# A change to a kernel

A Trainium2 kernel in raw Bass. Each change is traced through the code before it is run; then its result is given, and at the end why.

## The inputs

From the reference program:

~~~python
D_MODEL = 1024
BATCH = 1
SEQ = 2048
DEPTH = 1
D_LRU = D_MODEL // 2
D_CM = D_MODEL - D_LRU
D_MIX = D_LRU + D_CM
LRU_HEADS = 8
LRU_HEAD_DIM = D_LRU // LRU_HEADS
CM_GROUPS = 8
CONV_SHORT = 4
CONV_LONG = 31
LRU_C = 8.0
D_FF = ((8 * D_MODEL + 3 * 256 - 1) // (3 * 256)) * 256
D_IN = 2 * D_LRU + 2 * D_CM
EPS = 1e-6
kernel_name = "hymba_style_rglru_conformer_hybrid"
_drawn_inputs = setup_inputs
def setup_inputs(seed: int = 0) -> dict:
    key = jax.random.key(seed)
    ks = jax.random.split(key, 24)
    f32 = jnp.float32
    def nrm(k, shape, fan_in, scale=1.0):
        return jax.random.normal(k, shape, f32) * (scale * fan_in ** -0.5)
    def gain(k, shape):
        return 1.0 + 0.05 * jax.random.normal(k, shape, f32)
    def bias(k, shape):
        return 0.02 * jax.random.normal(k, shape, f32)
    u = jax.random.uniform(ks[9], (DEPTH, D_LRU), f32, 0.9, 0.999)
    a0 = u ** (1.0 / LRU_C)
    lru_lambda = jnp.log(a0) - jnp.log1p(-a0)
    return {
        "x": jax.random.normal(ks[0], (BATCH, SEQ, D_MODEL), f32),
        "norm_mix": gain(ks[1], (DEPTH, D_MODEL)),
        "w_in": nrm(ks[2], (DEPTH, D_MODEL, D_IN), D_MODEL),
        "conv4_w": nrm(ks[3], (DEPTH, CONV_SHORT, D_LRU), CONV_SHORT),
        "conv4_b": bias(ks[4], (DEPTH, D_LRU)),
        "gate_a_w": nrm(ks[5], (DEPTH, LRU_HEADS, LRU_HEAD_DIM, LRU_HEAD_DIM), LRU_HEAD_DIM),
        "gate_a_b": bias(ks[6], (DEPTH, D_LRU)),
        "gate_x_w": nrm(ks[7], (DEPTH, LRU_HEADS, LRU_HEAD_DIM, LRU_HEAD_DIM), LRU_HEAD_DIM),
        "gate_x_b": bias(ks[8], (DEPTH, D_LRU)),
        "lru_lambda": lru_lambda,
        "dw31_w": nrm(ks[10], (DEPTH, CONV_LONG, D_CM), CONV_LONG),
        "dw31_b": bias(ks[11], (DEPTH, D_CM)),
        "cm_ln_g": gain(ks[12], (DEPTH, D_CM)),
        "cm_ln_b": bias(ks[13], (DEPTH, D_CM)),
        "out_norm_lru": gain(ks[14], (DEPTH, D_LRU)),
        "out_norm_cm": gain(ks[15], (DEPTH, D_CM)),
        "w_out": nrm(ks[16], (DEPTH, D_MIX, D_MODEL), D_MIX, 0.5),
        "norm_ffn": gain(ks[17], (DEPTH, D_MODEL)),
        "w_gate": nrm(ks[18], (DEPTH, D_MODEL, D_FF), D_MODEL),
        "w_up": nrm(ks[19], (DEPTH, D_MODEL, D_FF), D_MODEL),
        "w_down": nrm(ks[20], (DEPTH, D_FF, D_MODEL), D_FF, 0.5),
        "norm_final": gain(ks[21], (D_MODEL,)),
    }
def setup_inputs(seed=0):
    import zlib
    import numpy as np
    out = dict(_drawn_inputs(seed))
    spreads = {}
    factors = {'gate_a_b': 8.0,
     'gate_x_b': 8.0,
     'dw31_b': 4.316,
     'cm_ln_g': 2.988,
     'cm_ln_b': 8.0,
     'out_norm_lru': 4.092,
     'out_norm_cm': 3.473,
     'norm_ffn': 3.088}
    for name, (base, spread) in spreads.items():
        noise = np.random.default_rng([zlib.crc32(name.encode()), seed]).standard_normal(out[name].shape)
        drawn = base * np.exp(spread * noise) if base else spread * noise
        out[name] = __import__('jax').numpy.asarray(drawn.astype(out[name].dtype))
    for name, factor in factors.items():
        out[name] = (out[name] * factor).astype(out[name].dtype)
    return out
~~~

## The kernel

This version passes the check below. Parts that the changes do not touch are left out, as marked.

~~~python
from contextlib import ExitStack
import concourse.bass as bass
from concourse import mybir
ALU = mybir.AluOpType
ACT = mybir.ActivationFunctionType
F32 = mybir.dt.float32
F32R = mybir.dt.float32r
BF16 = mybir.dt.bfloat16
P = 128
TILE = 512
KIB = 1024
EPS = 1e-6
LRU_C = 8.0
SCRATCH = 1024
def hybrid_block(nc, x, norm_mix, w_in, conv4_w, conv4_b, gate_a_w, gate_a_b, gate_x_w, gate_x_b,
                 lru_lambda, dw31_w, dw31_b, cm_ln_g, cm_ln_b, out_norm_lru, out_norm_cm,
                 w_out, norm_ffn, w_gate, w_up, w_down, norm_final, out):
    S, D = x.shape[1], x.shape[2]
    CH = conv4_b.shape[1]
    NJ = CH // P
    KD = D // P
    KH = KD // 2
    F = w_gate.shape[2]
    TAPS4, TAPS31 = conv4_w.shape[1], dw31_w.shape[1]
    HALF = 2 * TILE
# ... lines 26 to 28 left out
    TPH = HALF // P
    UNITS = NH * NJ
    PPAIRS = 2 * UNITS
    FI = F // P // 2
    WOQ = KD // 2
# ... lines 34 to 38 left out
    w_in_r = w_in.rearrange("a (k p) n -> p (a k) n", p=P)
# ... lines 40 to 46 left out
    R_BA, R_BX, R_LAM, R_LNG, R_LNB, R_ONL, R_ONC = range(R_C4B + 1, R_C4B + 8)
    NR = R_ONC + 1
# ... lines 49 to 54 left out
    with ExitStack() as ctx:
# ... lines 56 to 58 left out
        def sem(name):
            return ctx.enter_context(nc.semaphore(name))
        h_hi = at("h_hi", [P, KD, HALF], F32R, 0)
        h_lo = at("h_lo", [P, KD, HALF], F32R, 32 * KIB)
# ... lines 63 to 89 left out
        w_hi = [at(f"w_hi{s}", [P, 2, KD, P], F32R, (64 + 16 * s) * KIB) for s in range(2)]
        w_lo = [at(f"w_lo{s}", [P, 2, KD, P], F32R, (72 + 16 * s) * KIB) for s in range(2)]
# ... lines 92 to 98 left out
        w_raw = [at(f"w_raw{s}", [P, 2, KD, P], F32, o * KIB) for s, o in enumerate((128, 136, 200, 208))]
# ... lines 100 to 108 left out
        xt = [at(f"xt{s}", [P, D], F32, o * KIB) for s, o in enumerate((168, 172, 176, 160, 164, 200, 208, 212))]
# ... lines 110 to 127 left out
        ident = small("ident", P)
# ... lines 129 to 144 left out
        par_rows = hn[0]
# ... lines 146 to 153 left out
        SPP = len(CHUNKS)
# ... lines 155 to 173 left out
        ps = [ctx.enter_context(nc.psum_tensor(f"ps{b}", [P, TILE], F32)) for b in range(4)]
        acc = ctx.enter_context(nc.psum_tensor("acc", [P, HALF], F32))
        ps += [acc[:, 0:TILE], acc[:, TILE:HALF]]
        ps += [ctx.enter_context(nc.psum_tensor(f"ps{b}", [P, TILE], F32)) for b in (6, 7)]
        ps = [b[:, :] for b in ps]
        f32 = lambda ap: ap.bitcast(F32)
        s_par = sem("par_loaded")
# ... lines 181 to 183 left out
        s_part = sem("par_transposed")
# ... lines 185 to 192 left out
        s_hhi = sem("h_hi_ready")
        s_hlo = sem("h_lo_ready")
        s_aux_done = [sem(f"aux_done{b}") for b in range(2)]
        s_rr = sem("r_ready")
        s_w = [sem(f"w_loaded{s}") for s in range(2)]
        s_whi = sem("w_hi_ready")
        s_wlo = sem("w_lo_ready")
# ... lines 200 to 281 left out
        s_ost = sem("out_stored")
        MH = 2 * FI
# ... lines 284 to 301 stand in the diff
        TURN_FIRST = {(0, 1, 5): 0, (1, 0, 3): 1, (1, 0, 7): 2, (1, 1, 3): 3}
# ... lines 303 to 308 stand in the diff
        A_LO_DVE = {(0, 2): 1, (0, 3): 2, (0, 4): 3, (0, 5): 4}
        A_LO_DVE.update({(1, n): 5 + n for n in range(7)})
# ... lines 311 to 314 left out
        def xb(g):
            return g if g < 5 else g - 5 if g < TPH else (0, 1, 2, 5, 6, 7, 0, 1)[g - TPH]
        def x_loaded(g):
            b = xb(g)
            if b >= 3:
                return ((s_xr[2], 16), (s_xr[3], 16), (s_xr[0], 32), (s_xr[1], 16), (s_xr[0], 32))[b - 3]
            return s_x[b], 16 * sum(xb(o) == b for o in range(g + 1))
        def aux_x(g):
            return g if g < TPH else g + NS * (NJ - 1)
# ... lines 324 to 330 stand in the diff
            return w % 2 + 2 * (w // TPH) if w > 1 else 4 + w
        def from_sbuf(w):
            m = w // (TILE // P)
            first = w % (TILE // P)
            return m, nd[m][:, :, first * P:(first + 1) * P]
# ... lines 336 to 344 stand in the diff
        block = ctx.enter_context(nc.Block())
        @block.sync
        def _(sp_):
            def load_pair_from(q, a, b):
                sp_.dma_start(w_raw[q % 2][:, 0], a).then_inc(s_w[q % 2], 16)
                sp_.dma_start(w_raw[q % 2][:, 1], b).then_inc(s_w[q % 2], 16)
            def load_pair(q):
# ... lines 352 to 358 stand in the diff
                users = [o for o in range(g) if xb(o) == xb(g)]
                if users:
                    sp_.wait_ge(s_aux_done[1], aux_x(users[-1]) + 1)
                sp_.dma_start(xt[xb(g)][:, :], xr[g]).then_inc(x_loaded(g)[0], 16)
# ... lines 363 to 369 left out
                sp_.dma_start(y_scr[j, :, h * HALF:(h + 1) * HALF], gel[u % 2][:, :]).then_inc(s_yst[u % 2], 16)
            load_x(0)
# ... lines 372 to 380 stand in the diff
            for src, r, n in rows:
# ... lines 382 to 387 stand in the diff
                for b in range(P // HD):
                    sp_.dma_start(gw_raw[b * HD:(b + 1) * HD, :, g, b * HD:(b + 1) * HD],
                                  w[0].rearrange("(j b) i o -> b i j o", b=P // HD)[b]).then_inc(s_gw, 16)
            def load_norm(m):
                cols = slice(m * TILE, (m + 1) * TILE)
                sp_.dma_start(nd[m][:, :, :], d_scr[:, :, cols].rearrange("j p s -> p j s")).then_inc(s_nld[m], 16)
                sp_.dma_start(ny[m][:, :, :], y_scr[:, :, cols].rearrange("j p s -> p j s")).then_inc(s_nld[m], 16)
            def store_swish(m):
                cols = slice(m * TILE, (m + 1) * TILE)
                sp_.wait_ge(s_ysw, NJ * (m + 1))
                sp_.dma_start(d_scr[:, :, cols].rearrange("j p s -> p j s"), nd[m][:, :, :]).then_inc(s_yswst[m], 16)
            def units_stored(n):
                for s in range(2):
                    sp_.wait_ge(s_dst[s], 16 * n // 2)
# ... lines 402 to 408 stand in the diff
            def load_raw(q):
                if q < PPAIRS:
                    load_pair(q)
                elif q < PPAIRS + WOQ:
                    load_w_out(q - PPAIRS)
            def load_y(w):
                if w >= 2:
                    sp_.wait_ge(s_ylo, w - 1)
                cols = slice(w * P, (w + 1) * P)
                if w in DIRECT:
                    for half in (slice(0, NJ // 2), slice(NJ // 2, NJ)):
                        sp_.dma_start(y_raw[yb(w)][:, half], y_scr[half, :, cols].rearrange("j p s -> p j s")
                                      ).then_inc(s_yl[w % 2], 16)
                    return
                sp_.dma_start(y_raw[yb(w)][:, 0:NJ], y_scr[:, :, cols].rearrange("j p s -> p j s")).then_inc(s_yl[w % 2], 16)
                sp_.dma_start(y_raw[yb(w)][:, NJ:KD], d_scr[:, :, cols].rearrange("j p s -> p j s")).then_inc(s_yl[w % 2], 16)
# ... lines 425 to 438 left out
            def load_matrix(m, i=None):
# ... lines 440 to 442 left out
                if i is None:
                    cols = [slice(m // 2 % FI * 2 * P + n * P, m // 2 % FI * 2 * P + (n + 1) * P) for n in range(2)]
                else:
                    cols = [bass.ds(i * (2 * P) + n * P, P) for n in range(2)]
                for n, (k, c) in enumerate(((hi, 0), (lo, 0), (hi, 1), (lo, 1))):
                    sp_.dma_start(m_raw[b][:, n], source[:, k, cols[c]]).then_inc(s_mraw[b], 16)
            load_raw(2)
            load_raw(3)
            for u in range(UNITS):
# ... lines 452 to 459 left out
                elif u == UNITS - 1:
# ... lines 461 to 463 left out
                    sp_.wait_ge(s_pair[3], PPAIRS - 1)
# ... lines 465 to 478 left out
                if u == NJ:
                    units_stored(NJ)
                    sp_.wait_ge(s_aux_done[1], aux_x(NT - 1) + 1)
                    load_norm(0)
            sp_.wait_ge(s_rm1, 1)
            load_w_out(3)
# ... lines 485 to 491 stand in the diff
            store_y(UNITS - 2)
# ... lines 493 to 500 left out
            for w in range(NT):
# ... lines 502 to 524 left out
                if w == LOAD_AT:
                    for n in range(2):
                        sp_.wait_ge(s_h2st[n], 16 * TPH // 2)
                    sp_.wait_ge(s_out[3], TPH)
# ... lines 529 to 646 left out
        def _(pool):
            g = nc.gpsimd
            g.memset(gw_raw[:, :, :, :], 0.0).then_inc(s_init, 1)
            g.memset(ident[:, :], 0.0).then_inc(s_init, 1)
            g.memset(mean_w[:, :], 1.0 / CH).then_inc(s_init, 1)
# ... lines 652 to 655 left out
            g.memset(glu[1][:, 0:PAD31], 0.0).then_inc(s_init, 1)
            pool.wait_ge(s_init, 8)
# ... lines 658 to 674 stand in the diff
                s = u % 2
                for st in range(NS):
# ... lines 677 to 712 left out
            def fold(m, what):
                into = ny[m] if what == "lru" else nsq[m]
                source = nd[m] if what == "mean" else into
                pool.wait_ge(*{"mean": (s_nld[m], 32), "lru": (s_sqy, m + 1), "var": (s_sq, m + 1),
                               "cm": (s_sq2, m + 1)}[what])
                g.tensor_tensor(into[:, 0:2], source[:, 0:2], source[:, 2:4], ALU.add).then_inc(s_fold, 1)
                pool.wait_ge(s_fold, folded(m, what) - 1)
                g.tensor_tensor(into[:, 0], into[:, 0], into[:, 1], ALU.add).then_inc(s_fold, 1)
            def y_lo_part(w):
# ... lines 722 to 726 left out
                else:
                    g.tensor_tensor(y_lo[yb(w)][:, :, :], y_raw[yb(w)][:, :, :], f32(y_hi[yb(w)][:, :, :]),
                                    ALU.subtract).then_inc(s_ylo, 1)
            gated(0)
            for u in range(UNITS):
                if u == N0:
                    fold(0, "mean")
                if u == N0 + 1:
                    fold(0, "lru")
                    fold(0, "var")
                if 2 * u + 2 < PPAIRS:
# ... lines 738 to 742 left out
                if u < UNITS - 1:
                    short_sums(u)
# ... lines 745 to 751 stand in the diff
                    pool.wait_ge(s_chi, u + 1)
                    g.tensor_tensor(c_lo[:, :], cv[u % 2][:, :], f32(c_hi[:, :]), ALU.subtract).then_inc(s_clo, 1)
                if 2 * u + 3 < PPAIRS:
# ... lines 755 to 783 left out
            fold(1, "cm")
            for w in range(3, NT):
# ... lines 786 to 792 left out
                    a_low(1)
                for m, first in NORM_STEP.items():
# ... lines 795 to 802 stand in the diff
                c, st, source, what = ((0, 0, y2s, "11"), (1, 0, u2s, "12"), (1, 1, p5s, "22"))[n]
# ... lines 804 to 807 left out
            def quad_sums(k, part):
                pool.wait_ge(s_qld, 64 * (k + 1))
                for n, (into, x1, op, x2_, waits) in enumerate(((3, 2, ALU.add, 3, 0), (2, 0, ALU.subtract, 2, 1),
                                                                (0, 3, ALU.subtract, 0, 2), (1, 1, ALU.subtract, 0, 3))):
# ... lines 812 to 877 left out
        def _(act):
            a = nc.scalar
            steps = [0]
            def step(ins):
                steps[0] += 1
# ... lines 883 to 889 stand in the diff
            def x_std(g):
                act.wait_ge(*x_loaded(g))
                step(a.activation(junk[:, :], xt[xb(g)][:, :], ACT.Square, accum_out=ssq[:, g:g + 1]))
                a.activation(rstd[:, g:g + 1], ssq[:, g:g + 1], ACT.Sqrt, bias=eps[:, 0:1], scale=1.0 / D).then_inc(s_std, 1)
            def x_hi(g):
                i = g % TPH
                for b in range(2):
                    act.wait_ge(s_aux_done[b], aux_x(g) + 1)
                    if g == TPH and b == 0:
                        act.wait_ge(s_pair[1], PPAIRS // NH)
# ... lines 900 to 906 stand in the diff
            def squares_cm(m):
                act.wait_ge(s_dc, m + 1)
                a.activation(nsq[m][:, :, :], nd[m][:, :, :], ACT.Square).then_inc(s_sq, 1)
            def norm_std(m, bank):
                act.wait_ge(s_var, m + 1)
                a.activation(nrs[m][:, :], ps[bank], ACT.Sqrt, bias=eps[:, 0:1]).then_inc(s_nstd, 1)
            def norm_rms_lru(m, bank):
                act.wait_ge(s_rm2, m + 1)
                a.activation(rms[:, 8 * m:8 * m + 8:2], ps[bank][:, 0:4], ACT.Sqrt, bias=eps[:, 0:1]).then_inc(s_rsty, 1)
            def norm_rms_cm(m, bank):
                act.wait_ge(s_rm1, m + 1)
                a.activation(rms[:, 8 * m + 1:8 * m + 8:2], ps[bank][:, 0:4], ACT.Sqrt, bias=eps[:, 0:1]).then_inc(s_rsts, 1)
# ... lines 919 to 929 left out
            def evacuate(u, st, first, between=()):
                s = u % 2
                cols = slice(st * TILE, (st + 1) * TILE)
                done = 2 * u + (1 if first else 2)
                act.wait_ge(s_pair[2 * st], done)
                if first:
# ... lines 936 to 938 left out
                    a.copy(glu[s][:, PAD31 + st * TILE:PAD31 + (st + 1) * TILE], ps[2 * st]).then_inc(s_free[2 * st], 1)
                else:
                    if st == 0 and u >= 1:
                        act.wait_ge(s_prod, (TAPS4 - 1) * u)
                    a.copy(xl[:, PAD4 + st * TILE:PAD4 + (st + 1) * TILE], ps[2 * st]).then_inc(s_free[2 * st], 1)
# ... lines 944 to 957 left out
                if first:
                    if u >= 1:
                        act.wait_ge(s_glu, (NS + 1) * (u - 1) + st + 1)
                    a.activation(sg[:, cols], ps[2 * st + 1], ACT.Sigmoid).then_inc(s_free[2 * st + 1], 1)
                else:
                    if st == 0 and u >= 2:
                        act.wait_ge(s_yst[s], 16 * (u // 2))
                    a.activation(gel[s][:, cols], ps[2 * st + 1], ACT.Gelu_apprx_tanh).then_inc(s_free[2 * st + 1], 1)
# ... lines 966 to 990 left out
            def gates(u, tiles=range(NS)):
                j = u % NJ
                for st in tiles:
                    cols = slice(st * TILE, (st + 1) * TILE)
# ... lines 995 to 997 left out
                    a.activation(decay_of(u)[:, cols], ps[6], ACT.Sigmoid, bias=col(j, R_BA)).then_inc(s_rr, 1)
# ... lines 999 to 1001 left out
                    a.activation(ib[:, cols], ps[7], ACT.Sigmoid, bias=col(j, R_BX)).then_inc(s_ir, 1)
# ... lines 1003 to 1020 left out
            def w_out_hi(n):
                act.wait_ge(*w_out_loaded(n))
                if n == 0:
                    act.wait_ge(s_pair[3], PPAIRS)
                for e in range(2):
                    ins = a.activation(wo_hi[:, 2 * n + e], w_raw[n][:, e].rearrange("p k c -> p (k c)"),
                                       ACT.Copy, scale=w_out_gain(2 * n + e))
                ins.then_inc(s_whi, 1)
            def c_split(u):
# ... lines 1030 to 1032 left out
                a.copy(c_hi[:, :], cv[u % 2][:, :]).then_inc(s_chi, 1)
            def y_split(w):
                act.wait_ge(s_yl[w % 2], 32 * (w // 2 + 1))
# ... lines 1036 to 1042 stand in the diff
                    act.wait_ge(s_out[3], w - 1)
                if w in DIRECT:
                    m, late = from_sbuf(w)
                    act.wait_ge(s_ysw, NJ * (m + 1))
                    a.copy(y_hi[yb(w)][:, 0:NJ], y_raw[yb(w)][:, 0:NJ])
                    a.copy(y_hi[yb(w)][:, NJ:KD], late).then_inc(s_yhi, 1)
                else:
# ... lines 1050 to 1061 stand in the diff
            act.wait_ge(s_parc, 2)
            a.activation(sp[1][:, :], sp[0][:, :], ACT.Exp).then_inc(s_rate, 1)
            split_hi(1)
            act.wait_ge(s_gw, 16 * 4)
            a.copy(gw_hi[:, :, :, :], gw_raw[:, :, :, :]).then_inc(s_gws, 1)
            for u in range(UNITS):
                evacuate(u, 0, True)
                evacuate(u, 1, True)
                if 2 * u + 2 < PPAIRS:
                    split_hi(2 * u + 2)
# ... lines 1072 to 1118 left out
            two_minus(UNITS - 1)
            y_split(2)
# ... lines 1121 to 1127 stand in the diff
                    act.wait_ge(s_tr[b], w + 1)
                    a.copy(h2t[w % 2][:, 4 * b:4 * b + 4], ps[6 + b].rearrange("p (k s) -> p k s", k=4)
# ... lines 1130 to 1135 left out
            def a_high(n):
                a.copy(a_hi[n][:, :, :], a_raw[n][:, :, :]).then_inc(s_ahi, 1)
            def raw_hi(m, b, count):
                act.wait_ge(s_mraw[b], 64 * count)
                a.copy(b_hi[b][:, :, :, :], m_raw[b][:, 0:3]).then_inc(s_mhi, 1)
            def sums_hi(m, b):
                act.wait_ge(s_t, 4 * m + 4)
                a.copy(t_hi[b][:, :, :, :], t_sum[b][:, :, :, :]).then_inc(s_mhi, 1)
# ... lines 1144 to 1198 left out
            def copy_y(m, i, b, first=False):
# ... lines 1200 to 1204 left out
                a.copy(y2s[:, :], BANK_Y).then_inc(s_copy, 1)
            def copy_p5(m, i, b, first=False):
# ... lines 1207 to 1211 left out
                a.copy(p5s[:, :], BANK_Z).then_inc(s_copy, 1)
            def copy_u2(m, i, b, first=False):
# ... lines 1214 to 1218 left out
                a.copy(u2s[:, :], BANK_X[b]).then_inc(s_copy, 1)
# ... lines 1220 to 1268 left out
            def chunks_hi(j, f_free=None, wd_free=None):
# ... lines 1270 to 1273 left out
                a.copy(f_hi[j % 3][:, 0:n], f_raw[j % 2][:, 0:n]).then_inc(s_dhi, 1)
# ... lines 1275 to 1278 left out
                a.copy(wd_hi[j % 3][:, 0:n], wd_raw[j % 2][:, 0, 0:n]).then_inc(s_dhi, 1)
# ... lines 1280 to 1317 left out
        def _(dve):
            v = nc.vector
            steps = [0]
            def step(ins):
                steps[0] += 1
                ins.then_inc(s_dve, 1)
                dve.wait_ge(s_dve, steps[0])
            def x_norm(g):
# ... lines 1326 to 1329 left out
                v.scalar_tensor_tensor(out=xt[xb(g)][:, :], in0=xt[xb(g)][:, :], scalar=rstd[:, g:g + 1],
                                       in1=g_row[:, :], op0=ALU.mult, op1=ALU.mult).then_inc(s_xn, 1)
            def x_lo(g):
                i = g % TPH
# ... lines 1334 to 1340 stand in the diff
                v.tensor_copy(par[:, :], ps[3][:, 0:NJ * NR]).then_inc(s_parc, 1)
            def decay_input():
                dve.wait_ge(s_parc, 1)
                lam = par[:, R_LAM:NJ * NR:NR]
                step(v.tensor_scalar(sp[1][:, :], lam, -1.0, None, ALU.mult))
                v.tensor_tensor(sp[0][:, :], lam, sp[1][:, :], ALU.min).then_inc(s_parc, 1)
            def decay_rate():
                lam = par[:, R_LAM:NJ * NR:NR]
# ... lines 1349 to 1369 left out
            def pair_weights():
                taps = par[:, :].rearrange("p (j r) -> p j r", r=NR)
# ... lines 1372 to 1378 left out
            x_lo(0)
            x_lo(1)
# ... lines 1381 to 1388 stand in the diff
            pair_weights()
            gate_weights_lo()
            def norm_centre(m, bank):
                dve.wait_ge(s_mean, m + 1)
                v.tensor_tensor(nd[m][:, :, :], nd[m][:, :, :], ps[bank][:, None, :].broadcast_to([P, NJ, TILE]),
                                ALU.subtract).then_inc(s_dc, 1)
# ... lines 1395 to 1408 left out
            def scan(u):
                h, j = divmod(u, NJ)
                s = u % 2
                dve.wait_ge(s_sic, u + 1)
                dve.wait_ge(s_a, u + 1)
                if u == NJ:
                    dve.wait_ge(s_hl, NJ)
                v.tensor_tensor_scan(cv[s][:, :], decay_of(u)[:, :], su[:, :], 0.0 if h == 0 else hl[:, j:j + 1],
                                     ALU.mult, ALU.add).then_inc(s_h, 1)
                if h == 0:
# ... lines 1419 to 1425 stand in the diff
                                                 scalar=w_out_gain(k), in1=f32(wo_hi[:, k]),
                                                 op0=ALU.mult, op1=ALU.subtract)
                ins.then_inc(s_wlo, 1)
            def add_row(w, between=None):
                if w == 4:
                    norm_rms(1)
                if w % 4 == 0:
                    dve.wait_ge(s_rms, w // 4 + 1)
                dve.wait_ge(s_xr[w % 4], 16 * (w // 4 + 1 + (2, 1, 1, 1)[w % 4]))
                line = row[w % 4]
                for group in range(2):
                    if group and between:
                        between()
                    for dh in range(2):
                        e = 2 * group + dh
                        cols = slice(dh * TILE, (dh + 1) * TILE)
                        dve.wait_ge(s_out[e], w + 1)
                        if group:
                            dve.wait_ge(s_outf[dh], w + 1)
                        v.scalar_tensor_tensor(out=line[:, cols], in0=ps[e],
                                               scalar=rms[:, 2 * w + group:2 * w + group + 1],
                                               in1=line[:, cols], op0=ALU.mult, op1=ALU.add).then_inc(s_outf[e], 1)
            def short_taps(u):
                c = cv[u % 2]
                dve.wait_ge(s_tap0, u + 1)
                for k in range(1, TAPS4):
                    ins = v.scalar_tensor_tensor(out=c[:, :], in0=xl[:, k:k + HALF], scalar=col(u % NJ, R_C4 + k),
# ... lines 1453 to 1455 left out
                ins.then_inc(s_conv4, 1)
            def c_low(u):
                dve.wait_ge(s_chi, u + 1)
                v.tensor_tensor(c_lo[:, :], cv[u % 2][:, :], f32(c_hi[:, :]), ALU.subtract).then_inc(s_clo, 1)
            def beside(u, place):
# ... lines 1461 to 1477 left out
                if place == SCALE_AT:
                    norm_times(0)
                if place == SHORT_AT:
                    short_taps(u)
                for n in range(WOQ):
                    if place == W_OUT_AT[n]:
                        w_out_lo(n)
                        if n == 0:
# ... lines 1486 to 1496 stand in the diff
                h, j = divmod(u, NJ)
                t, d = glu[u % 2], dst[u % 2]
                even, odd = ps[4], ps[5]
                bias = col(j, R_DWB)
                done = {}
                def counted(name, ins):
                    steps[0] += 1
                    done[name] = steps[0]
                    ins.then_inc(s_dve, 1)
# ... lines 1506 to 1575 left out
            def weight_sum(m, b, n, loaded=None):
# ... lines 1577 to 1584 left out
                v.tensor_tensor(into, in0, in1, ALU.subtract).then_inc(s_t, 1)
# ... lines 1586 to 1589 left out
            def row_scaled(w):
                dve.wait_ge(s_std2, w + 1)
                step(v.reciprocal(rstd[:, w:w + 1], rstd[:, w:w + 1]))
# ... lines 1593 to 1599 stand in the diff
                                       in1=g_row[:, :], op0=ALU.mult, op1=ALU.mult).then_inc(s_hn, 1)
            def norm_between(w):
# ... lines 1602 to 1606 left out
            for w in range(NT):
                if w == 0:
                    add_row(2)
# ... lines 1610 to 1633 left out
            def sum12(m, i, b, first=False):
# ... lines 1635 to 1638 left out
                v.tensor_tensor(u2s[:, :] if b else gt[:, 1, 0:TILE], u2s[:, :], ps[0], ALU.add).then_inc(s_c, 1)
# ... lines 1640 to 1653 left out
            def f_sum6(i, first=False):
# ... lines 1655 to 1658 left out
                v.tensor_tensor(fs[:, 3], gt[:, 0, TILE:HALF], gt[:, 0, 0:TILE], ALU.subtract).then_inc(s_fsd, 1)
# ... lines 1660 to 1733 left out
            DOWN = (2, 3, 6, 7, 4, 5, 0, 1)
# ... lines 1735 to 1741 left out
            def down_sums(p, e):
# ... lines 1743 to 1746 left out
                for n, (r, dh, op) in enumerate(TO[m]):
                    tile = x2[row_tile(e, r)][:, dh * TILE:(dh + 1) * TILE]
                    ins = v.tensor_tensor(tile, tile, ps[DOWN[e]], op)
                ins.then_inc(s_downf, 1)
# ... lines 1751 to 1782 left out
        def _(pe):
            def product(bank, lhs, rhs, chunks, start=True, stop=True, before=None, more=False):
                for n, c in enumerate(chunks):
# ... lines 1786 to 1790 left out
                    mm = pe.matmul(bank, lhs[1](c), rhs[0](c), start=False, stop=last, skip_group_check=more)
                return mm
            def pair(whi, wlo, hhi, hlo, used, tile_ready=None, turn=None):
                for st in range(NS):
                    cols = slice(st * TILE, (st + 1) * TILE)
                    if tile_ready:
                        tile_ready(st)
                    for e in range(2):
                        if used is not None:
                            pe.wait_ge(s_free[2 * st + e], used)
                        product(ps[2 * st + e],
                                (lambda k: whi[:, e, k], lambda k: wlo[:, e, k]),
                                (lambda k: hhi[:, k, cols], lambda k: hlo[:, k, cols]),
                                range(KD), before=turn and (lambda k: turn(st, e, k))).then_inc(s_pair[2 * st + e], 1)
# ... lines 1805 to 1814 stand in the diff
                gates = sum(aux_g(u, st) < use for u in range(UNITS) for st in range(NS))
                if turned:
                    pe.wait_ge(s_hlo, 2 * (turned - 1) + b + 1)
                if gates:
                    pe.wait_ge(s_rr if b == 0 else s_ir, gates)
            def summed(m, what):
                if (m, what) in FOLDS:
                    pe.wait_ge(s_fold, folded(m, what))
                    return (ny if what == "lru" else nsq)[m], 1
                tile, ready = {"mean": (nd[m], s_nld[m]), "lru": (ny[m], s_sqy),
                               "var": (nsq[m], s_sq), "cm": (nsq[m], s_sq2)}[what]
                pe.wait_ge(ready, 32 if what == "mean" else m + 1)
                return tile, NJ
            def norm_rows(m, what, bank, done):
                tile, chunks = summed(m, what)
                for j in range(chunks):
                    mm = pe.matmul(ps[bank], mean_w[:, :], tile[:, j], start=j == 0, stop=j == chunks - 1)
                mm.then_inc(done, 1)
            def norm_columns(m, what, bank, done):
                tile, chunks = summed(m, what)
                for t in range(TILE // P):
                    for j in range(chunks):
                        mm = pe.matmul(ps[bank][:, t:t + 1], tile[:, j, t * P:(t + 1) * P], mean_w[:, 0:1],
                                       start=j == 0, stop=j == chunks - 1)
                mm.then_inc(done, 1)
            def norm_mean(m, bank):
                norm_rows(m, "mean", bank, s_mean)
            def norm_var(m, bank):
                norm_rows(m, "var", bank, s_var)
            def norm_sums_lru(m, bank):
                norm_columns(m, "lru", bank, s_rm2)
            def norm_sums_cm(m, bank):
                norm_columns(m, "cm", bank, s_rm1)
# ... lines 1848 to 1860 stand in the diff
                        pe.wait_ge(s_parc, 1)
                def turn(st, e, k):
                    if q % 2 == 1 and q > 1 and (st, e, k) == GATES_REST:
                        gates_tile(q // 2 - 1, 1)
                    if q in (2 * N0 + 2, 2 * N0 + 4) and (st, e, k) == NORM_BETWEEN:
                        pe.wait_ge(s_rr, NS * (q // 2 - 1))
                        pe.wait_ge(s_ir, NS * (q // 2 - 1))
                        if q == 2 * N0 + 2:
                            norm_mean(0, 6)
# ... lines 1870 to 1875 stand in the diff
                    if r == 2 * NJ - 1 and h + 1 < NH and (st, e, k) in TURN_FIRST:
                        turn_x((h + 1) * TPH + TURN_FIRST[st, e, k])
                pair(w_hi[q % 2], w_lo[q % 2], h_hi, h_lo, q if q else None, tiles if r == 0 else None, turn)
# ... lines 1879 to 1889 left out
            def gates_tile(u, st):
                j = u % NJ
                cols = slice(st * TILE, (st + 1) * TILE)
# ... lines 1893 to 1905 left out
            pe.wait_ge(s_free[3], PPAIRS)
# ... lines 1907 to 1909 left out
            def turn_h2(w):
                pe.wait_ge(s_hn, w + 1)
                for b in range(2):
# ... lines 1913 to 1916 left out
                    for k in range(4):
                        c = (4 * b + k) * P
                        mm = pe.transpose(ps[6 + b][:, k * P:(k + 1) * P], hn[w % 2][:, c:c + P], ident[:, :])
                    mm.then_inc(s_tr[b], 1)
            for b in range(4):
                pe.wait_ge(s_free[b], PPAIRS)
# ... lines 1923 to 1940 left out
            for w in range(NT):
                b = yb(w)
                pe.wait_ge(s_ylo, w + 1)
                for group in range(2):
# ... lines 1945 to 1951 stand in the diff
                            norm_steps(w)
                        cols = slice(dh * TILE, (dh + 1) * TILE)
                        if w:
                            pe.wait_ge(s_outf[e], w)
                        elif e == 3:
                            gates_tile(UNITS - 1, 1)
                            pe.wait_ge(s_dc, 2)
                        product(ps[e],
                                (lambda k: y_hi[b][:, k], lambda k: y_lo[b][:, k]),
                                (lambda k: wo_hi[:, k, cols], lambda k: wo_lo[:, k, cols]),
                                range(group * NJ, (group + 1) * NJ)).then_inc(s_out[e], 1)
# ... lines 1963 to 2023 left out
            DOWN = (2, 3, 6, 7, 4, 5, 0, 1)
# ... lines 2025 to 2030 left out
            def down_step(j):
                p, k = STEPS[j]
                pe.wait_ge(s_dlo, 2 * j + 2)
                for e in range(NB):
# ... lines 2035 to 2038 left out
                    mm = down_product(j, e, k == 0, k == SPP - 1)
                    if k == SPP - 1:
                        mm.then_inc(s_down, 1)
                if k < SPP - 1:
                    mm.then_inc(s_down, 1)
# ... lines 2044 to 2048 left out
            for e in range(NB):
                mm = down_product(last - 1, e, False, False)
# ... lines 2051 to 2071 left out
~~~

## The check

Each version is built for the chip and then run in the instruction-level simulator with its race detector on. The run must end, and the outputs must be finite and agree with the reference within bounds. A version can fail by a data race, a semaphore race, a deadlock, NaN or inf, wrong values, a read of memory that it has not written, or a refusal by the build. The simulator fills memory that was never written with NaN and refuses most reads of bytes that still belong to an earlier tile.

## Change 1, to the kernel above

~~~diff
--- before.py
+++ after.py
@@ -284,18 +284,18 @@
         MATS = NH * MH
         QUADS = (1, 3, 5, 7)
         N0 = NJ + 1
+        FIRST_APART = 1
         EVENS = TAPS31 // 2 + 1
         SUMS_AT, SPLIT_AT = 8, EVENS
         CONV_END = EVENS + 1 + EVENS // 2
         SCAN_AT, CENTRE_AT = CONV_END, 16
         W_OUT_AT = (12, 12, 13, 13)
         INVERSE_AT, SCALE_AT = CONV_END, 3
-        CENTRE_AT_LAST, ROW_AT = 13, (15, CONV_END)
+        CENTRE_AT_LAST, ROW_AT = 13, (14, CONV_END)
         X_EARLY = {NJ - 3: range(TPH, TPH + 3), NJ - 2: range(TPH + 3, NT - 2)}
         X_NORM_AT = {NT - 2: 13, NT - 1: 14}
         X_LO_AT = (10, 11, 12, 14, 15, 16, 17, 19)
         SHORT_AT = 12
-        SCAN_AT_LAST = 14
         NORM_STEP = {2: 3, 3: 5}
         DIRECT = (0, TPH // 2, TPH // 2 + 1)
         TURNED = {3: (0, 1), 4: (2, 3)}
@@ -303,6 +303,7 @@
         TURN_REST_FIRST = {(0, 0, 0): 4, (0, 0, 3): 5, (0, 0, 6): 6, (0, 1, 1): 7}
         TURN_REST = {(0, 0, 0): 4, (0, 0, 4): 5, (0, 1, 0): 6, (0, 1, 4): 7}
         GATES_REST = (0, 0, 5)
+        PARAMETERS_AT = (0, 1, 4)
         NORM_BETWEEN = (0, 1, 2)
         LOAD_AT, SUM_AT = 9, (11, 12)
         A_LO_POOL = {(0, 0): 1, (0, 1): 2, (0, 6): 3}
@@ -324,7 +325,7 @@
         def aux_g(u, st):
             return (TPH if u < NJ - 1 else NT) + NS * u + st
         FOLDS = [(0, "mean"), (0, "lru"), (0, "var"), (1, "var"), (1, "cm")]
-        FOLDS += [(2, "mean"), (2, "var"), (2, "lru"), (3, "mean"), (2, "cm"), (3, "var"), (3, "lru"), (3, "cm")]
+        FOLDS += [(2, "mean"), (2, "lru"), (2, "var"), (3, "mean"), (2, "cm"), (3, "lru"), (3, "var"), (3, "cm")]
         def folded(m, what):
             return 2 * (FOLDS.index((m, what)) + 1)
         def yb(w):
@@ -336,9 +337,13 @@
         def decay_of(u):
             return uw[u // (UNITS - 1)]
         AUX_USES = NT + NS * UNITS
+        def w_loaded(q):
+            return s_w[q % 2], 32 * (q // 2 + 1) + (16 if q % 2 else -16)
+        def turn_bank(g, b):
+            return ps[4 + b] if g < TPH and g % 2 else ps[6 + b]
         def w_out_loaded(n):
             q = PPAIRS + n
-            return ((s_w[q % 2], 32 * (q // 2 + 1)), (s_w[q % 2], 32 * (q // 2 + 1)),
+            return (w_loaded(q), w_loaded(q),
                     (s_gw, 16 * 4 + 32), (s_par, 16 * 11 + 32))[n]
         def w_out_gain(k):
             return col(k % NJ, R_ONL if k < NJ else R_ONC)
@@ -352,7 +357,7 @@
                 u, which = divmod(q, 2)
                 j = u % NJ
                 if q >= 2:
-                    sp_.wait_ge(s_wlo, q - 1)
+                    sp_.wait_ge(s_wlo, FIRST_APART + q - 1)
                 c0 = 2 * CH * (1 - which) + j * P
                 load_pair_from(q, w_in_r[:, :, c0:c0 + P], w_in_r[:, :, c0 + CH:c0 + CH + P])
             def load_x(g):
@@ -372,9 +377,10 @@
             sp_.dma_start(g_row[:, :], norm_mix.broadcast_to([P, D])).then_inc(s_gmix, 16)
             load_x(1)
             load_x(2)
-            load_pair(0)
+            sp_.dma_start(w_raw[0][:, 0], w_in_r[:, :, 2 * CH:2 * CH + P]).then_inc(s_w[0], 16)
             load_x(3)
             load_x(4)
+            sp_.dma_start(w_raw[0][:, 1], w_in_r[:, :, 3 * CH:3 * CH + P]).then_inc(s_w[1], 16)
             rows = [(dw31_w[0], R_DW, TAPS31), (dw31_b, R_DWB, 1), (conv4_w[0], R_C4, TAPS4), (conv4_b, R_C4B, 1),
                     (gate_a_b, R_BA, 1), (gate_x_b, R_BX, 1), (lru_lambda, R_LAM, 1), (cm_ln_g, R_LNG, 1),
                     (cm_ln_b, R_LNB, 1), (out_norm_lru, R_ONL, 1), (out_norm_cm, R_ONC, 1)]
@@ -382,6 +388,7 @@
                 sp_.dma_start(par_rows[r:r + n, 0:CH], src).then_inc(s_par, 16)
             for g in range(5, TPH):
                 load_x(g)
+            sp_.wait_ge(s_whi, 2)
             load_pair(1)
             sp_.wait_ge(s_init, 1)
             for g, w in enumerate((gate_a_w, gate_x_w)):
@@ -402,7 +409,7 @@
                     sp_.wait_ge(s_yst[s], 16 * n // 2)
             def load_w_out(n):
                 if n < 2:
-                    sp_.wait_ge(s_wlo, PPAIRS + n - 1)
+                    sp_.wait_ge(s_wlo, FIRST_APART + PPAIRS + n - 1)
                 for e in range(2):
                     sp_.dma_start(w_raw[n][:, e].rearrange("p k c -> p (k c)"),
                                   w_out_r[:, 2 * n + e]).then_inc(w_out_loaded(n)[0], 16)
@@ -485,7 +492,7 @@
             load_y(2)
             for w in range(3):
                 load_residual(w)
-            sp_.wait_ge(s_wlo, PPAIRS + 3)
+            sp_.wait_ge(s_wlo, FIRST_APART + PPAIRS + 3)
             sp_.dma_start(g_row[:, :], norm_ffn.broadcast_to([P, D])).then_inc(s_gmix, 16)
             sp_.wait_ge(s_aux_done[1], AUX_USES)
             load_y(3)
@@ -658,17 +665,15 @@
             g.affine_select(out=ident[:, :], in_=ident[:, :], compare_op=ALU.not_equal, fill=1.0, base=0,
                             pattern=[[-1, P]], channel_multiplier=1).then_inc(s_init, 1)
             def split_lo(q):
-                pool.wait_ge(s_whi, q + 1)
+                pool.wait_ge(s_whi, FIRST_APART + q + 1)
                 g.tensor_tensor(w_lo[q % 2][:, :, :, :], w_raw[q % 2][:, :, :, :], f32(w_hi[q % 2][:, :, :, :]),
                                 ALU.subtract).then_inc(s_wlo, 1)
             def output(u):
                 pool.wait_ge(s_h, u + 1)
                 g.tensor_tensor(gel[u % 2][:, :], gel[u % 2][:, :], cv[u % 2][:, :], ALU.mult).then_inc(s_fin, 1)
-            pool.wait_ge(s_whi, 1)
             for e in range(2):
-                for c in (slice(0, KH), slice(KH, KD)):
-                    ins = g.tensor_tensor(w_lo[0][:, e, c], w_raw[0][:, e, c], f32(w_hi[0][:, e, c]), ALU.subtract)
-            ins.then_inc(s_wlo, 1)
+                pool.wait_ge(s_whi, e + 1)
+                g.tensor_tensor(w_lo[0][:, e], w_raw[0][:, e], f32(w_hi[0][:, e]), ALU.subtract).then_inc(s_wlo, 1)
             split_lo(1)
             def gated(u):
                 h, j = divmod(u, NJ)
@@ -745,7 +750,7 @@
                 if u == UNITS - 1:
                     pool.wait_ge(s_conv4, UNITS)
                     y_lo_part(0)
-                    pool.wait_ge(s_wlo, PPAIRS + WOQ)
+                    pool.wait_ge(s_wlo, FIRST_APART + PPAIRS + WOQ)
                 if u >= 1:
                     scan_input(u - 1)
                 if u < UNITS - 1:
@@ -795,8 +800,8 @@
                     if w == {2: 3, 3: 6}[m]:
                         fold(m, "mean")
                     if w - first == 2:
+                        fold(m, "lru")
                         fold(m, "var")
-                        fold(m, "lru")
                     if w - first == 4:
                         fold(m, "cm")
             def hidden(m, i, n):
@@ -883,7 +888,7 @@
                 ins.then_inc(s_act, 1)
                 act.wait_ge(s_act, steps[0])
             def split_hi(q):
-                act.wait_ge(s_w[q % 2], 32 * (q // 2 + 1))
+                act.wait_ge(*w_loaded(q))
                 if q >= 2:
                     act.wait_ge(s_pair[3], q - 1)
                 a.copy(w_hi[q % 2][:, :, :, :], w_raw[q % 2][:, :, :, :]).then_inc(s_whi, 1)
@@ -900,7 +905,7 @@
                     if g == TPH + TPH // 2 and b == 0:
                         act.wait_ge(s_pair[3], PPAIRS // NH)
                     a.copy(h_hi[:, 4 * b:4 * b + 4, i * P:(i + 1) * P],
-                           ps[6 + b].rearrange("p (k s) -> p k s", k=4)).then_inc(s_hhi, 1)
+                           turn_bank(g, b).rearrange("p (k s) -> p k s", k=4)).then_inc(s_hhi, 1)
             def squares_lru(m):
                 act.wait_ge(s_nld[m], 32)
                 a.activation(ny[m][:, :, :], ny[m][:, :, :], ACT.Square).then_inc(s_sqy, 1)
@@ -1036,7 +1041,7 @@
                 if w == 0:
                     act.wait_ge(s_conv31, UNITS - 1)
                 elif w == 1:
-                    act.wait_ge(s_wlo, PPAIRS + 1)
+                    act.wait_ge(s_wlo, FIRST_APART + PPAIRS + 1)
                 elif w == 2:
                     act.wait_ge(s_fin, UNITS - 1)
                 elif w >= 4:
@@ -1050,12 +1055,20 @@
                     a.copy(y_hi[yb(w)][:, :, :], y_raw[yb(w)][:, :, :]).then_inc(s_yhi, 1)
             act.wait_ge(s_init, 9)
             step(a.activation(rstd[:, 0:1], eps[:, 0:1], ACT.Sqrt))
+            def first_weights_hi(e):
+                act.wait_ge(s_w[e], 16)
+                a.copy(w_hi[0][:, e], w_raw[0][:, e]).then_inc(s_whi, 1)
             for g in range(3):
                 x_std(g)
             x_hi(0)
-            split_hi(0)
+            first_weights_hi(0)
             x_hi(1)
-            for g in range(3, TPH):
+            x_std(3)
+            x_hi(2)
+            x_std(4)
+            x_hi(3)
+            first_weights_hi(1)
+            for g in range(5, TPH):
                 x_std(g)
                 x_hi(g - 1)
             x_hi(TPH - 1)
@@ -1121,7 +1134,7 @@
             y_split(3)
             def h2_copy(w):
                 if w == 0:
-                    act.wait_ge(s_wlo, PPAIRS + WOQ)
+                    act.wait_ge(s_wlo, FIRST_APART + PPAIRS + WOQ)
                 elif w >= 2:
                     act.wait_ge(s_h2st[w % 2], 16 * (w // 2))
                 for b in range(2):
@@ -1334,7 +1347,7 @@
                 for b in range(2):
                     dve.wait_ge(s_hhi, 2 * g + b + 1)
                     cols = slice(i * P, (i + 1) * P)
-                    v.tensor_tensor(h_lo[:, 4 * b:4 * b + 4, cols], ps[6 + b].rearrange("p (k s) -> p k s", k=4),
+                    v.tensor_tensor(h_lo[:, 4 * b:4 * b + 4, cols], turn_bank(g, b).rearrange("p (k s) -> p k s", k=4),
                                     f32(h_hi[:, 4 * b:4 * b + 4, cols]), ALU.subtract).then_inc(s_hlo, 1)
             def parameters():
                 dve.wait_ge(s_part, 1)
@@ -1381,8 +1394,7 @@
             for g in range(3, TPH):
                 x_norm(g)
                 x_lo(g - 1)
-                if g == 6:
-                    parameters()
+            parameters()
             x_lo(TPH - 1)
             decay_input()
             decay_rate()
@@ -1419,7 +1431,7 @@
                     dve.wait_ge(s_h, u + 1)
                     v.tensor_copy(hl[:, j:j + 1], cv[s][:, HALF - 1:HALF]).then_inc(s_hl, 1)
             def w_out_lo(n):
-                dve.wait_ge(s_whi, PPAIRS + n + 1)
+                dve.wait_ge(s_whi, FIRST_APART + PPAIRS + n + 1)
                 for e in range(2):
                     k = 2 * n + e
                     ins = v.scalar_tensor_tensor(out=wo_lo[:, k], in0=w_raw[n][:, e].rearrange("p k c -> p (k c)"),
@@ -1486,11 +1498,9 @@
                             c_low(u)
                 if place == CENTRE_AT_LAST:
                     norm_centre(1, 3)
-                if place == SCAN_AT_LAST:
-                    scan(u - 1)
                 if place == ROW_AT[0]:
                     norm_rms(0)
-                    add_row(0)
+                    add_row(0, lambda: scan(u - 1))
                 if place == ROW_AT[1]:
                     add_row(1)
             def conv31(u):
@@ -1593,7 +1603,7 @@
                 if w == 0:
                     dve.wait_ge(s_gmix, 32)
                     dve.wait_ge(s_rm1, 1)
-                    dve.wait_ge(s_wlo, PPAIRS + WOQ)
+                    dve.wait_ge(s_wlo, FIRST_APART + PPAIRS + WOQ)
                 if w >= 2:
                     dve.wait_ge(s_tr[1], w - 1)
                 v.scalar_tensor_tensor(out=hn[w % 2][:, :], in0=row[w % 4][:, :], scalar=rstd[:, w:w + 1],
@@ -1805,10 +1815,13 @@
             def turn_x(g):
                 pe.wait_ge(s_xn, g + 1)
                 for b in range(2):
-                    free_aux(b, aux_x(g))
+                    if g >= TPH:
+                        free_aux(b, aux_x(g))
+                    elif g >= 2:
+                        pe.wait_ge(s_hlo, 2 * (g - 2) + b + 1)
                     for k in range(4):
                         c = (4 * b + k) * P
-                        mm = pe.transpose(ps[6 + b][:, k * P:(k + 1) * P], xt[xb(g)][:, c:c + P], ident[:, :])
+                        mm = pe.transpose(turn_bank(g, b)[:, k * P:(k + 1) * P], xt[xb(g)][:, c:c + P], ident[:, :])
                     mm.then_inc(s_aux_done[b], 1)
             def free_aux(b, use):
                 turned = sum(aux_x(g) < use for g in range(NT))
@@ -1848,13 +1861,14 @@
             pe.wait_ge(s_init, 9)
             for g in range(TPH // 2):
                 turn_x(g)
-            pe.wait_ge(s_par, 16 * 11)
-            for j in range(NJ):
-                mm = pe.transpose(ps[3][:, j * NR:(j + 1) * NR], par_rows[0:NR, j * P:(j + 1) * P], ident[0:NR, 0:NR])
-            mm.then_inc(s_part, 1)
+            def turn_parameters():
+                pe.wait_ge(s_par, 16 * 11)
+                for j in range(NJ):
+                    mm = pe.transpose(ps[3][:, j * NR:(j + 1) * NR], par_rows[0:NR, j * P:(j + 1) * P], ident[0:NR, 0:NR])
+                mm.then_inc(s_part, 1)
             def project(q):
                 h, r = divmod(q, 2 * NJ)
-                pe.wait_ge(s_wlo, q + 1)
+                pe.wait_ge(s_wlo, q + 1 if q == 0 else FIRST_APART + q + 1)
                 def tiles(st):
                     pe.wait_ge(s_hlo, 2 * (h * TPH + (st + 1) * TILE // P))
                     if q == 0 and st == 1:
@@ -1870,6 +1884,10 @@
                         else:
                             norm_var(0, 7)
                             norm_sums_lru(0, 6)
+                    if q == 0 and (st, e, k) == (0, 1, 0):
+                        pe.wait_ge(s_wlo, FIRST_APART + 1)
+                    if q == 0 and (st, e, k) == PARAMETERS_AT:
+                        turn_parameters()
                     turns = (TURN_REST if h else TURN_REST_FIRST) if r == 0 else {}
                     if (st, e, k) in turns:
                         turn_x(h * TPH + turns[st, e, k])
@@ -1945,7 +1963,7 @@
                     if group:
                         norm_sums(w)
                     if w == 0:
-                        pe.wait_ge(s_wlo, PPAIRS + WOQ // 2 * (group + 1))
+                        pe.wait_ge(s_wlo, FIRST_APART + PPAIRS + WOQ // 2 * (group + 1))
                     for dh in range(2):
                         e = 2 * group + dh
                         if e == 3:
~~~

### Trace

**Step 1. The hunks.**
- Constants: `FIRST_APART = 1`, `ROW_AT` first place 15→14, `SCAN_AT_LAST` dropped, `PARAMETERS_AT = (0, 1, 4)`.
- `FOLDS`: lru before var for m=2, 3.
- Helpers `w_loaded` (`s_w` counts) and `turn_bank` (banks 4/5 for odd g below TPH).
- SP: pair 0 is loaded as halves on `s_w[0]` and `s_w[1]`. `load_pair(1)` waits `s_whi` 2. `s_wlo` waits gain one.
- Pool: two increments of `s_wlo` for pair 0, fold order, `s_whi` waits plus one.
- - ACT: `first_weights_hi(e)` twice, between the x steps, `turn_bank` reads.
- DVE: `turn_bank` reads, `parameters()` after the loop, `scan(u - 1)` inside `add_row(0)`.
- PE: `turn_x` waits, parameter transposes inside `project(0)`, split wait for pair 0.

**Step 2. Counts of `s_w`.** PPAIRS = 16. `w_loaded(0)` is 16, `w_loaded(2)` is 48 = 16+32, `w_loaded(1)` is 48 = 16+32. For q=16 it is 272 = 16+8·32. For q=17 it is 304 = 16+9·32. All are full totals. Can `s_w[1] >= 16` be met by pair 1's engines? `sp_.wait_ge(s_whi, 2)` stands before `load_pair(1)`, and the second `s_whi` increment comes from the copy behind that wait. For `s_w[0]`, `load_pair(2)` waits `s_wlo` ≥ 2, which follows both copies. Partial increments cannot mix, which is the hazard that the Trainium skill's DMA page describes for two in-flight DMAs sharing a semaphore.

**Step 3. `s_whi` and `s_wlo`.** ACT gives 1 and 2 for the halves, then 3 for pair 1; `split_lo(1)` waits 3. Pool gives 1 and 2, then 3 for pair 1; `project(1)` waits 3. Reload of q=2 waits 2, so w_raw[0] has been read in both halves. q=15 waits 15, which is 1 + the 14 pairs 0..13. `load_w_out(0)` waits 16: pairs 0..14, so w_raw[0] is free. `w_out_lo(0)` waits `s_whi` 18 = 1+16+1. The shifted totals agree. Waits in omitted lines cannot be inspected.

**Step 4. Pair 0 in PE.** `project(0)` waits `s_wlo` 1, covering `w_hi[0][:, 0]` and `w_lo[0][:, 0]`. The e=1 weights are first used at (0,1,0), where `turn` waits for 2. The call of `before` is in omitted lines; its name and its use per chunk point to a place ahead of the matmul. Pool's second half waits `s_whi` 2, issued by ACT after `x_hi(3)`.

**Step 5. Start order, a possible cycle.** PE `turn_x(2)` waits `s_hlo` 1 and 2, from `x_lo(0)`; `turn_x(3)` waits 3 and 4, from `x_lo(1)`. Both precede the DVE loop. ACT runs x_std(3), x_hi(2), x_std(4), x_hi(3). DVE runs x_norm(3), x_lo(2), x_norm(4), x_lo(3). x_lo(2) needs x_hi(2), which needs turn 2: met. x_norm(4) needs x_std(4), which ACT issues after x_hi(2): met. `tiles(0)` wants `s_hlo` 8, given by x_lo(3), which needs x_hi(3) and so turn 3: met. Tile 4's load is ahead of the second weight half, so nothing there waits.

**Step 6. Rest of the turns.** turn 4 is at (0,0,0), turn 5 at (0,0,3) with x_norm(5) after x_std(5), turn 6 at (0,0,6) waiting `s_hlo` 9 and 10 from x_lo(4), turn 7 at (0,1,1) waiting 11 and 12 from x_lo(5). SP's `load_x(7)` needs only turn 2. SP then waits `s_whi` 2, and `first_weights_hi(1)` waits only for data that SP has already issued. No cycle closes.

**Step 7. Parameters.** DVE reaches `parameters()` after x_norm(7) and x_lo(6), before x_lo(7). PE gives `s_part` at (0,1,4), after turn 7, and then `tiles(1)` waits `s_hlo` 16 and `s_parc` 1. DVE needs only `s_part`, so this drains. Bank 3 takes 4·44 = 176 columns and is first used by the product at st=1, e=1, after `s_parc`. The open product at (0,1) is in bank 1, so the transposes' bit clearing, which the Trainium skill's PSUM page limits to the written bank, does not touch it.

**Step 8. Is `par_rows` (hn[0]) overwritten before the later read?** ACT waits `s_parc` 2 before `split_hi(1)` and every `evacuate`. Pool stands in `split_lo(1)` behind that. SP's `load_pair(1)` and gate-weight loads had no order against these transposes before either, and w_raw[0]'s reload waited only for its low part. No new writer gets between on the printed lines; the address of hn[0] is left out.

**Step 9. Banks 4 and 5.** Writes of g=3, 5, 7 wait for x_lo(g-2) in the same bank. ACT reads after `s_aux_done[b] >= g+1`, and DVE reads after `s_hhi >= 2g+b+1`, so the three engines alternate. The next printed users are `even, odd = ps[4], ps[5]` in `conv31`, behind x_lo(7) on DVE, whose waits cover ACT's read. Where `junk` lives is left out, so whether it shares these banks cannot be settled. Banks 6 and 7: turn 8 and the first gate tile use `free_aux`, whose `s_hlo` count covers all eight earlier turns.

**Step 10. Does `scan(6)` inside `add_row(0)` block what group 0 awaits?** Group 0 needs products e=0, 1 of row 0. These need `s_ylo` 1 and `s_wlo` 19. Pool does `y_lo_part(0)` after `s_conv4` 8, from `short_taps(7)` at place 12, ahead of scan_input(6). The w_out low parts are at places 12 and 13. ACT's `y_split(0)` needs conv31 of u=6 only. `y_split(2)`, which does need output(6) (`s_fin` 7), follows `two_minus(7)`, while `scan(6)` itself needs only `s_sic` 7 and `s_a` 7. `decay_of(7)` is the other buffer, so gates of u=7 need not wait for the scan. PE's e=3 path wants `gates_tile(7, 1)` and `s_dc` 2; the centre is at place 13. The residual's waits are in omitted lines, but the printed order issues it before `store_y(6)`. The lambda binds this call's u = 7.

**Step 11. Folds.** Pool order: w=3 mean2; w=5 lru2, var2; w=6 mean3; w=7 cm2, then lru3, var3; w=9 cm3. The new `FOLDS` is the same list, so each `folded` value fits its increment. `squares_lru` needs only `s_nld`, so putting lru first adds no visible dependency on var. ACT's placement of it is omitted.

**Step 12. Weighing.** The counts, the bank hand-over and the start sequence all close on printed lines. The riskiest new access is the odd-tile transposes into banks 4 and 5, closed by `pe.wait_ge(s_hlo, 2 * (g - 2) + b + 1)` and by the waits of x_lo(7), which stand on DVE before `conv31`. What remains open is omitted, among it `junk`'s place, and waits around the residual load and scan. A pass is expected.

Verdict before the run: it passes the check (chance of passing: 83 in 100).

### Result

The version passed the check. It also gave the right result on a Trainium2 chip.

## Why change 1 passed

A near version failed with a semaphore race:

~~~text
SemaphoreRace: Activation (I-2231) waits for semaphore $121 w_loaded1 >= 16, which can be met by SP (I-237) (incremented it to 16) and also by SP (I-256) (incremented it to 48): on hardware the wait may pass after either.
~~~

From that version to this one:

~~~diff
--- before.py
+++ after.py
@@ -389,4 +389,5 @@
             for g in range(5, TPH):
                 load_x(g)
+            sp_.wait_ge(s_whi, 2)
             load_pair(1)
             sp_.wait_ge(s_init, 1)
~~~

`s_w[1]` now counts the second half of pair 0 (to 16), then both halves of pair 1 (to 48), and later loads after that. ACT waits only for 16 before `a.copy(w_hi[0][:, e], w_raw[0][:, e])` with e = 1. What keeps that wait unambiguous is SP's `sp_.wait_ge(s_whi, 2)` ahead of `load_pair(1)`: the second `s_whi` increment comes from the very copy that stands behind the wait for 16, so pair 1 cannot add to the semaphore before ACT has passed it.

The near version differs by that one line. Its message names `w_loaded1 >= 16`, met by I-237, which raised it to 16 (by its count the half load of pair 0), and by I-256, which raised it to 48 (likely the second DMA of `load_pair(1)`).

The rule comes from the message: a wait must not be open to an increment that it does not count and that is ordered neither after the wait nor after the increments that it counts. The Trainium skill's DMA page gives the hardware reason: each DMA adds its 16 engine by engine, so two in flight on one semaphore can fill the count before the first has landed. ACT could then split a partly stale half; that damage was not run. `s_w[0]` is closed too: `load_pair(2)` waits `s_wlo` 2, after both copies. The run also met no cycle in the new start order.

The trace in hindsight. The forecast was right. Step 2 decided it: it asked whether pair 1's engines could meet the wait for 16 and closed that with the line that the near version lacks. Recounted: `w_loaded` gives 16, 48, 48, 272 and 304 for q = 0, 1, 2, 16, 17; `s_wlo` 19 gates group 0 of row 0; the parameters take 4·44 = 176 columns. One claim of step 10 is too strong: `y_split(0)` does not need `conv31` of u=6 only, since the printed code also has it wait for `s_yl[0]` 32 and, as w = 0 is in `DIRECT`, for `s_ysw` 4. The pass shows no deadlock from these waits. Step 4 rested on left-out lines for where `before` is called, step 8 for the address of `hn[0]`, step 9 for the place of `junk`, step 10 for the residual's waits, step 11 for ACT's order. The pass reports no fault from any of these, and the chip run gave the right result, though no run isolates them.

To carry over. When a load is split so that one part signals on a semaphore that a later load also uses, check that the later load is issued only after an event that follows the wait for the first part, or that follows the increments which that wait counts.
